# A change to a kernel

A Trainium2 kernel in Tile for eight cores. Each change is traced through the code before it is run; then its result is given, and at the end why.

## The inputs

From the reference program:

~~~python
D_MODEL = 1024
BATCH = 1
SEQ = 512
DEPTH = 2
N_MIXERS = 2
N_SSD_LAYERS = (DEPTH + 1) // 2
N_DSA_LAYERS = DEPTH // 2
EPS = 1e-6
SSD_EXPAND = 2
SSD_D_INNER = SSD_EXPAND * D_MODEL
SSD_HEAD_DIM = 64
SSD_HEADS = SSD_D_INNER // SSD_HEAD_DIM
SSD_GROUPS = 8
SSD_HEADS_PER_GROUP = SSD_HEADS // SSD_GROUPS
SSD_STATE = 128
SSD_CONV = 4
SSD_CHUNK = 128
SSD_GN = SSD_GROUPS * SSD_STATE
SSD_CONV_DIM = SSD_D_INNER + 2 * SSD_GN
SSD_PROJ = SSD_D_INNER + SSD_CONV_DIM + SSD_HEADS
ATT_HEADS = 16
ATT_KV_HEADS = 4
ATT_Q_PER_KV = ATT_HEADS // ATT_KV_HEADS
ATT_HEAD_DIM = 64
IDX_HEADS = 8
IDX_HEAD_DIM = 64
TOPK_MAX = 256
Q_BLOCK = 128
DSA_Q_END = ATT_HEADS * ATT_HEAD_DIM
DSA_K_END = DSA_Q_END + ATT_KV_HEADS * ATT_HEAD_DIM
DSA_V_END = DSA_K_END + ATT_KV_HEADS * ATT_HEAD_DIM
DSA_QI_END = DSA_V_END + IDX_HEADS * IDX_HEAD_DIM
DSA_KI_END = DSA_QI_END + IDX_HEAD_DIM
DSA_PROJ = DSA_KI_END + IDX_HEADS
MOE_GROUPS = 4
MOE_EXPERTS_PER_GROUP = 4
MOE_TOPK = 2
~~~

The reference program's inputs, by name, type and shape, before any split over the cores:

~~~text
x: bfloat16 [1, 512, 1024]
c: bfloat16 [1, 1024]
ada_w: bfloat16 [2, 1024, 6144]
ada_b: bfloat16 [2, 6144]
norm_mix: bfloat16 [2, 1024]
norm_ffn: bfloat16 [2, 1024]
ssd_w_in: bfloat16 [1, 1024, 6176]
ssd_conv_w: bfloat16 [1, 4, 4096]
ssd_conv_b: bfloat16 [1, 4096]
ssd_dt_bias: bfloat16 [1, 32]
ssd_a_log: bfloat16 [1, 32]
ssd_d: bfloat16 [1, 32]
ssd_norm: bfloat16 [1, 2048]
ssd_w_out: bfloat16 [1, 2048, 1024]
dsa_w_in: bfloat16 [1, 1024, 2120]
dsa_q_norm: bfloat16 [1, 64]
dsa_k_norm: bfloat16 [1, 64]
dsa_w_out: bfloat16 [1, 1024, 1024]
moe_w_group: bfloat16 [2, 1024, 4]
moe_b_group: bfloat16 [2, 4]
moe_w_expert: bfloat16 [2, 1024, 16]
moe_b_expert: bfloat16 [2, 16]
moe_w1: bfloat16 [2, 16, 1024, 256]
moe_w3: bfloat16 [2, 16, 1024, 256]
moe_w2: bfloat16 [2, 16, 256, 1024]
~~~

## The kernel

This version passes the check below. Parts that the changes do not touch are left out, as marked.

~~~python
import concourse.bass as bass
from concourse import mybir
from concourse.masks import make_identity
F32 = mybir.dt.float32
BF = mybir.dt.bfloat16
F16 = mybir.dt.float16
I32 = mybir.dt.int32
AF = mybir.ActivationFunctionType
ALU = mybir.AluOpType
AX = mybir.AxisListType
G8 = [list(range(8))]
EPS = 1e-6
NEG = -1e30
def input_shard_spec():
    e8 = ("core_a", "core_b", "hbm")
    return {
        "ada_w": (None, None, e8),
        "ada_b": (None, e8),
        "moe_w1": (None, e8, None, None),
        "moe_w3": (None, e8, None, None),
        "moe_w2": (None, e8, None, None),
    }
def kernel(tc, ins, outs):
    nc = tc.nc
    V, S, PE, GP, SY = nc.vector, nc.scalar, nc.tensor, nc.gpsimd, nc.sync
    out = outs[0]
    pid = nc.partition_id()
    def mm(o, l, r, start, stop):
        PE.matmul(o, l, r, start=start, stop=stop)
    def bc(cc, d, s, p, q):
        kind, p = p
        return cc.remote_dma_broadcast_einops(d, s, remote_sem=cc.sems[q], sizes={"a": 16} if "(c a)" in p else None, **{kind: p})
    def gather(dst, src, pat):
        with tc.collective(replica_groups=G8, shared_outs=[d for d in dst], sems=1) as cc:
            tot = 0
            for d, s, p in zip(dst, src, pat):
                tot += bc(cc, d, s, p, 0)
            cc.wait_inc(cc.sems[0], tot, acquire=[d for d in dst])
    from contextlib import ExitStack
    with ExitStack() as es:
        cst = es.enter_context(tc.sbuf_pool(name="cst", bufs=1))
        ps = es.enter_context(tc.psum_pool(name="ps", bufs=8))
        def bank(shape, dt=F32):
            return ps.tile(shape, dt, name="bank", tag="bank")
        identf = cst.tile([128, 128], F32, name="identf")
        make_identity(nc, identf[:])
        identb = cst.tile([128, 128], BF, name="identb")
        V.tensor_copy(identb[:], identf[:])
        ones = cst.tile([128, 128], F32, name="ones")
        V.memset(ones[:], 1.0)
        blk = cst.tile([128, 128], F32, name="blk")
# ... lines 52 to 54 left out
        one2 = cst.tile([1, 2], BF, name="one2")
        V.memset(one2[:], 0.0)
        V.memset(one2[:, 0:1], 1.0)
        onek = cst.tile([1, 128], BF, name="onek")
        V.memset(onek[:], 1.0)
        oner = cst.tile([1, 64], BF, name="oner")
        V.memset(oner[:], 1.0)
        sel = cst.tile([4, 512], F32, name="sel")
        GP.memset(sel[:], 1.0)
        GP.affine_select(out=sel[:], in_=sel[:], pattern=[[1, 512]], compare_op=ALU.is_ge, fill=0.0, base=0, channel_multiplier=-128)
        GP.affine_select(out=sel[:], in_=sel[:], pattern=[[-1, 512]], compare_op=ALU.is_ge, fill=0.0, base=127, channel_multiplier=128)
        maskn = cst.tile([128, 4, 128], BF, name="maskn")
        GP.memset(maskn[:], 0.0)
        GP.affine_select(out=maskn[:], in_=maskn[:], pattern=[[0, 4], [1, 128]], compare_op=ALU.is_ge, fill=NEG, base=0, channel_multiplier=-1)
        dsel = cst.tile([128, 128], F32, name="dsel")
        V.tensor_add(dsel[:, 0:64], identf[:, 0:64], identf[:, 64:128])
        V.tensor_copy(dsel[:, 64:128], dsel[:, 0:64])
        maskb = cst.tile([128, 512], F32, name="maskb")
        x0T = cst.tile([128, 8, 64], F32, name="x0T")
        x1T = cst.tile([128, 8, 64], F32, name="x1T")
        modA = [cst.tile([128, 8, 6], F32, name=f"modA{i}") for i in range(2)]
        vT = cst.tile([128, 40], F32, name="vT")
        aM = [cst.tile([128, 8], F32, name=f"aM{i}") for i in range(4)]
        wr = [cst.tile([128, 8, 20], BF, name=f"wr{i}") for i in range(2)]
        br = [cst.tile([1, 20], BF, name=f"br{i}") for i in range(2)]
        qn = cst.tile([128, 2], F32, name="qn")
        wp = es.enter_context(tc.sbuf_pool(name="wp", bufs=1))
        w1 = wp.tile([128, 2, 8, 256], BF, name="w1")
        w3 = wp.tile([128, 2, 8, 256], BF, name="w3")
        w2 = wp.tile([128, 2, 2, 1024], BF, name="w2")
        def load_moe(i, eng):
            for e in range(2):
                eng.dma_start(out=w1[:, e], in_=ins["moe_w1"][i, e].rearrange("(k p) f -> p k f", p=128))
                eng.dma_start(out=w3[:, e], in_=ins["moe_w3"][i, e].rearrange("(k p) f -> p k f", p=128))
            for e in range(2):
                eng.dma_start(out=w2[:, e], in_=ins["moe_w2"][i, e].rearrange("(f p) d -> p f d", p=128))
        def mod(i, j):
            return modA[i][:].rearrange("p r j -> p (r j)")[:, 8 * j:8 * j + 8]
        def rsqrt(y, v, tmp):
            V.tensor_scalar(y.bitcast(I32), v.bitcast(I32), -0.5, 1595932665.0, ALU.mult, ALU.add)
            for a, b in ((-0.703952253, 0.703952253 * 2.38924456), (-0.5, 1.5)):
                V.tensor_mul(tmp, y, y)
                V.scalar_tensor_tensor(tmp, tmp, a, v, ALU.mult, ALU.mult)
                V.scalar_tensor_tensor(y, tmp, b, y, ALU.add, ALU.mult)
        pAg = tc.sbuf_pool(name="pA", bufs=1)
        pA = pAg.__enter__()
        t = lambda shape, dt, name, **k: pA.tile(shape, dt, name=name, **k)
        vrow = t([40, 128], BF, "vrow")
        SY.dma_start(out=vrow[0:8, :], in_=ins["c"][0].rearrange("(k p) -> k p", p=128))
        x_sb = t([128, 4, 1024], BF, "x_sb", tag="xsb")
# ... lines 105 to 109 left out
        def load_ada(i):
            for h in range(2):
                SY.dma_start(out=adaw[i][:, 4 * h:4 * h + 4], in_=ins["ada_w"][i].rearrange("(k p) n -> p k n", p=128)[:, 4 * h:4 * h + 4])
# ... lines 113 to 129 left out
        for tt, (base, w) in enumerate([(0, 256), (128, 256), (2048, 128), (3072, 128)]):
# ... lines 131 to 150 left out
        def warm(n, l, r):
            p = bank([128, 512])
            for _ in range(n):
                mm(p[0:l.shape[1], :], l, r, True, True)
        tp = bank([128, 512], BF)
        PE.transpose(tp[:, 0:8], vrow[0:8, :], identb[0:8, 0:8])
        cond = t([128, 8], F32, "cond")
        S.activation(cond[:], tp[:, 0:8], AF.Silu)
        chl = t([128, 8, 2], BF, "chl")
        V.tensor_copy(chl[:, :, 0], cond[:])
        V.tensor_sub(chl[:, :, 1], cond[:], chl[:, :, 0])
        def ada(i):
            p = bank([128, 6, 2, 2])
            for h in range(2):
                for j in range(6):
                    for k in range(4 * h, 4 * h + 4):
                        mm(p[:, j, h, :], adaw[i][:, k, 128 * j:128 * j + 128], chl[:, k, :], k % 4 == 0, h == 0 and k == 3)
                    if h == 1:
                        mm(p[:, j, h, :], adab[:, i, 128 * j:128 * j + 128], one2[:], False, True)
            m = cst.tile([128, 6], F32, name=f"mloc{i}")
            V.tensor_reduce(m[:], p[:].rearrange("p j h q -> p j (h q)"), axis=AX.X, op=ALU.add)
            gather([modA[i][:]], [m[:]], [("repeat", "R p f -> S p R f")])
            V.scalar_tensor_tensor(aM[2 * i][:], mod(i, 1), 1.0, vT[:, 8 + 8 * i:16 + 8 * i], ALU.add, ALU.mult)
            V.scalar_tensor_tensor(aM[2 * i + 1][:], mod(i, 4), 1.0, vT[:, 24 + 8 * i:32 + 8 * i], ALU.add, ALU.mult)
        tp = bank([128, 512], BF)
        PE.transpose(tp[:, 0:40], vrow[:], identb[0:40, 0:40])
        V.tensor_copy(vT[:], tp[:, 0:40])
        ada(0)
        ss = t([128, 4], F32, "ss")
        junks = t([128, 2, 1024], BF, "junks", tag="Xd")
        for c in range(4):
            junk = junks[:, c % 2]
            if c % 2:
                V.tensor_tensor_reduce(junk, x_sb[:, c, :], x_sb[:, c, :], 1.0, 0.0, ALU.mult, ALU.add, ss[:, c:c + 1])
            else:
                S.activation(junk, x_sb[:, c, :], AF.Square, accum_out=ss[:, c:c + 1])
        V.tensor_scalar(ss[:], ss[:], 1.0 / 1024, EPS, ALU.mult, ALU.add)
        rs = t([128, 4], F32, "rs")
        rtmp = t([128, 4], F32, "rtmp")
        def bcast_rstd(ss, rs):
            rsqrt(rs[:], ss[:], rtmp[:])
            rbp = bank([128, 512])
            for c in range(4):
                dg = t([128, 128], F32, "dg", bufs=4)
                V.tensor_scalar(dg[:], identf[:], rs[:, c:c + 1], None, ALU.mult)
                mm(rbp[:, 128 * c:128 * c + 128], ones[:], dg[:], True, True)
            return rbp
        def xtr(k):
            tp = bank([128, 512], BF)
            for c in range(4):
                PE.transpose(tp[:, 128 * c:128 * c + 128], x_sb[:, c, 128 * k:128 * k + 128], identb[:])
            return tp
        tps = [xtr(k) for k in range(4)]
        rbp = bcast_rstd(ss, rs)
        rb = t([128, 512], F32, "rb")
        V.tensor_copy(rb[:], rbp[:])
        warm(3, identf[:], rb[:])
        hh = t([128, 8, 2, 512], BF, "hh")
        xr = [t([128, 4, 512], F32, f"xr{q}", tag=f"xr{q}") for q in range(2)]
        for k in range(4):
            V.tensor_mul(xr[0][:, k, :], tps[k][:], rb[:])
        for k in range(4, 8):
            V.tensor_mul(xr[1][:, k - 4, :], xtr(k)[:], rb[:])
        for k in range(8):
            h32 = t([128, 512], F32, "h32", bufs=3)
            S.activation(h32[:], xr[k // 4][:, k % 4, :], AF.Identity, bias=mod(0, 0)[:, k:k + 1], scale=aM[0][:, k:k + 1])
            V.tensor_copy(hh[:, k, 0, :], h32[:])
            (GP if k % 2 else V).tensor_sub(hh[:, k, 1, :], h32[:], hh[:, k, 0, :])
        def projs(cols):
            out = [bank([128, 512]) for _ in cols]
            for k in range(8):
                for p, (c0, w) in zip(out, cols):
                    for q in range(2):
                        mm(p[0:w, :], wi[:, k, c0:c0 + w], hh[:, k, q, :], k == 0 and q == 0, k == 7 and q == 1)
            return out
        pdt, pB_, pC_ = projs([(768, 4), (512, 128), (640, 128)])
        tp = bank([128, 512], BF)
        PE.transpose(tp[:, 0:20], crow[:], identb[0:20, 0:20])
        cT = t([128, 20], F32, "cT")
        V.tensor_copy(cT[:], tp[:, 0:20])
# ... lines 231 to 238 left out
        dskip = t([128, 4], F32, "dskip")
# ... lines 240 to 248 left out
        Acs = t([4, 512], F32, "Acs")
        for c in range(4):
            V.tensor_tensor_scan(Acs[:, 128 * c:128 * c + 128], ones[0:4, :], dA[:, 128 * c:128 * c + 128], 0.0, ALU.mult, ALU.add)
        def conv(tt, p, dst):
            u = t([128, 515], F32, "u", bufs=2)
            V.memset(u[:, 0:3], 0.0)
            S.copy(u[:, 3:515], p[:])
            acc = t([128, 512], F32, "acc", bufs=2)
            V.tensor_scalar(acc[:], u[:, 0:512], cT[:, 4 * tt:4 * tt + 1], cT[:, 16 + tt:17 + tt], ALU.mult, ALU.add)
            for j in range(1, 4):
                V.scalar_tensor_tensor(acc[:], u[:, j:j + 512], cT[:, 4 * tt + j:4 * tt + j + 1], acc[:], ALU.mult, ALU.add)
            S.activation(dst, acc[:], AF.Silu)
        BT = t([128, 512], F32, "BT")
        CT = t([128, 512], F32, "CT")
        xs = t([128, 2, 512], F32, "xs")
        conv(2, pB_, BT[:])
        conv(3, pC_, CT[:])
        px = projs([(256, 128)]) + projs([(384, 128)])
        conv(0, px[0], xs[:, 0, :])
        conv(1, px[1], xs[:, 1, :])
        tcp = bank([128, 2, 4, 4])
        for c in range(4):
            PE.transpose(tcp[:, 0, c, :], dtT[:, 128 * c:128 * c + 128], identf[0:4, 0:4])
            PE.transpose(tcp[:, 1, c, :], Acs[:, 128 * c:128 * c + 128], identf[0:4, 0:4])
        cols = t([128, 2, 4, 4], F32, "cols")
        V.tensor_copy(cols[:], tcp[:])
        ncol = t([128, 4, 4], F32, "ncol")
        V.tensor_scalar(ncol[:], tcp[:, 1], -1.0, None, ALU.mult)
        Dm = t([128, 4, 4, 128], F32, "Dm", tag="xr1")
        ce = t([128, 3, 4, 4], F32, "ce")
        for j in range(4):
            p = bank([128, 512])
            mm(p[:], sel[:, 128 * j:128 * j + 128], Acs[:], True, False)
            mm(p[:], identb[:], maskn[:].rearrange("p c l -> p (c l)"), False, True)
            V.tensor_copy(ce[:, 0, :, j], p[:].rearrange("p (c l) -> p c l", c=4)[:, :, 127])
            for c in range(4):
                S.activation(Dm[:, c, j, :], p[:, 128 * c:128 * c + 128], AF.Exp, bias=ncol[:, c, j:j + 1])
        V.tensor_add(ce[:, 1], ce[:, 0], ncol[:])
        V.tensor_copy(ce[:, 2], cols[:, 1])
        S.activation(ce[:], ce[:], AF.Exp)
        chd, decE, eA = ce[:, 0], ce[:, 1], ce[:, 2]
        szt = t([128, 4, 256], F32, "szt")
        def zproj(cp):
            p = bank([128, 2, 256])
            for cc_ in range(2):
                c = 2 * cp + cc_
                for k in range(8):
                    for q in range(2):
                        mm(p[:, cc_, :], hh[:, k, q, 128 * c:128 * c + 128], wi[:, k, 0:256], k == 0 and q == 0, k == 7 and q == 1)
            S.activation(szt[:, 2 * cp:2 * cp + 2, :], p[:], AF.Silu)
        zproj(0)
        cb = bank([128, 4, 128])
        for c in range(4):
            mm(cb[:, c, :], BT[:, 128 * c:128 * c + 128], CT[:, 128 * c:128 * c + 128], True, True)
        for c in range(4):
            V.tensor_mul(Dm[:, c], Dm[:, c], cb[:, c, :].unsqueeze(1).to_broadcast([128, 4, 128]))
        bp = bank([128, 4, 128])
        for c in range(4):
            PE.transpose(bp[:, c, :], BT[:, 128 * c:128 * c + 128], identf[:])
        Bt = t([128, 4, 128], F32, "Bt")
        S.copy(Bt[:], bp[:])
        Xd = t([128, 4, 4, 64], F32, "Xd", tag="Xd")
        Xe = t([128, 4, 4, 64], F32, "Xe", tag="Xe")
        XD = t([128, 4, 4, 64], F32, "XD", tag="xr0")
        for cp in range(2):
            xp = bank([128, 2, 4, 64])
            for cc_ in range(2):
# ... lines 316 to 321 left out
            for c in (2 * cp, 2 * cp + 1):
                if c < 3:
                    GP.tensor_mul(Xe[:, c], Xd[:, c], decE[:, c, :].unsqueeze(2).to_broadcast([128, 4, 64]))
        for c in range(4):
            GP.tensor_mul(XD[:, c], XD[:, c], dskip[:].unsqueeze(2).to_broadcast([128, 4, 64]))
        prev = t([128, 4, 4, 64], F32, "prev", tag="prev")
        for c in range(3):
            sp = bank([128, 256])
# ... lines 330 to 333 left out
            else:
                V.tensor_mul(prev[:, c + 1], prev[:, c], chd[:, c, :].unsqueeze(2).to_broadcast([128, 4, 64]))
                V.tensor_add(prev[:, c + 1], prev[:, c + 1], spv)
        zproj(1)
        tp = bank([128, 512], BF)
        for k in range(8):
            PE.transpose(tp[:, 64 * k:64 * k + 64], xo[:, 128 * k:128 * k + 128], identb[0:64, 0:64])
        S.copy(x0T[:].rearrange("p k t -> p (k t)"), tp[:])
        y2 = t([128, 4, 256], F32, "y2", tag="xsb")
        sqj = t([128, 256], F32, "sqj")
        for c in range(4):
            yb = bank([128, 2, 256])
            for j in range(4):
                mm(yb[:, 0, 64 * j:64 * j + 64], Dm[:, c, j, :], Xd[:, c, j, :], True, True)
            if c:
                mm(yb[:, 1, :], CT[:, 128 * c:128 * c + 128], prev[:, c].rearrange("p j d -> p (j d)"), True, True)
                V.tensor_mul(y2[:, c].rearrange("p (j d) -> p j d", j=4), yb[:, 1, :].rearrange("p (j d) -> p j d", j=4), eA[:, c, :].unsqueeze(2).to_broadcast([128, 4, 64]))
                V.tensor_add(XD[:, c].rearrange("p j d -> p (j d)"), XD[:, c].rearrange("p j d -> p (j d)"), y2[:, c])
            V.tensor_add(y2[:, c], yb[:, 0, :], XD[:, c].rearrange("p j d -> p (j d)"))
            V.tensor_mul(y2[:, c], y2[:, c], szt[:, c])
            S.activation(sqj[:], y2[:, c], AF.Square, accum_out=ss[:, c:c + 1])
        V.tensor_scalar(ss[:], ss[:], 1.0 / 256, EPS, ALU.mult, ALU.add)
        rsqrt(rs[:], ss[:], rtmp[:])
        yT = [bank([128, 512]) for _ in range(2)]
        for c in range(4):
            V.scalar_tensor_tensor(y2[:, c], y2[:, c], rs[:, c:c + 1], nwb[:], ALU.mult, ALU.mult)
# ... lines 360 to 369 left out
        pc = cst.tile([128, 1], I32, name="pc")
        GP.iota(pc[:], pattern=[[0, 1]], base=0, channel_multiplier=1)
        io = t([128, 1024], I32, "io", tag="prev")[:, 0:624]
        GP.iota(io, pattern=[[1, 624]], base=-112, channel_multiplier=0)
# ... lines 374 to 383 left out
        V.tensor_scalar(iof[:, 0:624], iof[:, 0:624], pf[:, 2:3], NEG, ALU.is_gt, ALU.mult)
        V.tensor_copy(maskb[:], iof[:, bass.ds(112 - pid * 16, 512)])
        gather([yrecv[:].rearrange("p r t h i -> p r (t h i)")], [ysend[:].rearrange("p s t h i -> p s (t h i)")], [("rearrange", "R p S f -> S p R f")])
        ada(1)
        hsq = cst.tile([128, 8, 64], F32, name="hsq")
        hxa = cst.tile([128, 8, 64], F32, name="hxa")
        hsp = cst.tile([128, 4, 64], F32, name="hsp")
        def stat(x, a, pc, p):
            s = slice(2 * pc, 2 * pc + 2)
            S.activation(hsq[:, s], x[:, s], AF.Square)
            GP.tensor_mul(hxa[:, s], x[:, s], a[:, s].unsqueeze(2).to_broadcast([128, 2, 64]))
            V.tensor_add(hsp[:, pc], hsq[:, 2 * pc], hsq[:, 2 * pc + 1])
            mm(p[:], ones[:], hsp[:, pc], pc == 0, pc == 3)
# ... lines 397 to 410 left out
        t2 = lambda shape, dt, name, **k: pB.tile(shape, dt, name=name, **k)
        wd = t2([128, 8, 2120], BF, "wd")
        wo = t2([128, 8, 1024], BF, "wo")
        def gate(dst, src):
            V.tensor_copy(dst, src)
        def load_dsa(src):
            gate(wd[0:1, :, 0], src[0:1, 0:8])
            gate(wo[0:1, :, 0], src[0:1, 0:8])
            for q in range(4):
                SY.dma_start(out=wd[:, 2 * q:2 * q + 2], in_=ins["dsa_w_in"][0].rearrange("(k p) n -> p k n", p=128)[:, 2 * q:2 * q + 2])
            for b in range(2):
                SY.dma_start(out=wo[:, 4 * b:4 * b + 4], in_=ins["dsa_w_out"][0].rearrange("(k p) n -> p k n", p=128)[:, 4 * b:4 * b + 4])
        def make_h(p, sh, hl):
            v = t2([128, 64], F32, "hv")
            r = t2([128, 64], F32, "hr")
            tm = t2([128, 64], F32, "htm")
            V.tensor_scalar(v[:], p[:], 1.0 / 1024, EPS, ALU.mult, ALU.add)
            rsqrt(r[:], v[:], tm[:])
            for f in range(2):
                s = slice(4 * f, 4 * f + 4)
                V.tensor_mul(hsq[:, s], hxa[:, s], r[:].unsqueeze(1).to_broadcast([128, 4, 64]))
            for f in range(2):
                s = slice(4 * f, 4 * f + 4)
                V.tensor_add(hsq[:, s], hsq[:, s], sh[:, s].unsqueeze(2).to_broadcast([128, 4, 64]))
                S.copy(hl[:, 0, s, :], hsq[:, s])
            for f in range(2):
                s = slice(4 * f, 4 * f + 4)
                V.tensor_sub(hl[:, 1, s, :], hsq[:, s], hl[:, 0, s, :])
        def moe(i, hst):
            hl = t2([128, 2, 8, 64], F16, "hl", bufs=2)
            make_h(hst, mod(i, 3), hl)
            hall = t2([128, 2, 8, 4, 64], F16, "hall")
            with tc.collective(replica_groups=G8, shared_outs=[hall[:, 0], hall[:, 1]], sems=2) as cc:
                inc = [bc(cc, hall[:, f].rearrange("p r k t -> p r (k t)"), hl[:, 0, 4 * f:4 * f + 4, :].rearrange("p k t -> p (k t)"), ("repeat", "R p f -> S p R f"), f) for f in range(2)]
                for f in range(2):
                    cc.wait_inc(cc.sems[f], inc[f], acquire=[hall[:, f]])
            rp = bank([64, 20])
            for k in range(8):
                for q in range(2):
# ... lines 450 to 471 left out
            S.activation(cm2[:], el[:].rearrange("p g e -> p (g e)"), AF.Exp, bias=nv)
            V.tensor_scalar(cm[:], el[:].rearrange("p g e -> p (g e)"), mxs[:, 1:2], gs, ALU.is_ge, ALU.mult)
            V.tensor_mul(cm[:], cm[:], cm2[:])
            ctp = bank([16, 64])
            PE.transpose(ctp[:], cm[:], identf[0:64, 0:64])
            cs = t2([16, 64], F32, "cs")
            V.tensor_copy(cs[:], ctp[:])
            cr = t2([2, 8, 64], F32, "cr")
            gather([cr[:]], [cs[:]], [("rearrange", "R (S e) t -> S e R t")])
            if i == 0:
                load_dsa(cr[:, 0, :])
            hid = t2([128, 2, 2, 512], F16, "hid")
            cb = []
            for e in range(2):
                for f in range(2):
                    pp = []
                    for w in (w1, w3):
                        p = bank([128, 512])
                        for k in range(8):
                            mm(p[:], w[:, e, k, 128 * f:128 * f + 128], hall[:, k // 4, :, k % 4, :], k == 0, k == 7)
                        pp.append(p)
                    s = t2([128, 512], F32, "s", tag="s", bufs=4)
                    S.activation(s[:], pp[0][:], AF.Silu)
                    if not cb:
                        for ee in range(2):
                            cbp = bank([128, 512])
                            mm(cbp[:], sel[0:2, 128 * ee:128 * ee + 128], cr[:].rearrange("e r t -> e (r t)"), True, True)
                            c_ = t2([128, 512], F32, f"cb{ee}")
                            S.copy(c_[:], cbp[:])
                            cb.append(c_)
                    GP.tensor_mul(s[:], s[:], cb[e][:])
                    V.tensor_mul(hid[:, e, f, :], s[:], pp[1][:])
            return hid
        def moe_out(i, hid, odt, sink):
            osend = [t2([128, 8, 2, 64], odt, f"osend{q}") for q in range(4)]
            orecv = [t2([128, 8, 2, 64], odt, f"orecv{q}") for q in range(4)]
            with tc.collective(replica_groups=G8, shared_outs=[o[:] for o in orecv], sems=4) as cc:
                inc = []
                for pc in range(4):
                    for dd in range(2):
                        d = 2 * pc + dd
                        p = bank([128, 512])
                        n = 0
                        for e in range(2):
                            for f in range(2):
                                mm(p[:], w2[:, e, f, 128 * d:128 * d + 128], hid[:, e, f, :], n == 0, n == 3)
                                n += 1
                        o, pv = osend[pc][:, :, dd, :], p[:].rearrange("p (r t) -> p r t", r=8)
                        if d % 2:
                            S.activation(o, pv, AF.Copy, scale=mod(i, 5)[:, d:d + 1])
                        else:
                            V.tensor_scalar(o, pv, mod(i, 5)[:, d:d + 1], None, ALU.mult)
                    inc.append(bc(cc, orecv[pc][:].rearrange("p r d t -> p r (d t)"), osend[pc][:].rearrange("p s d t -> p s (d t)"), ("rearrange", "R p S f -> S p R f"), pc))
                for pc in range(4):
                    cc.wait_inc(cc.sems[pc], inc[pc], acquire=[orecv[pc][:]])
            for pc in range(4):
                sink(pc, orecv[pc])
        hid = moe(0, hst)
        hst = bank([128, 64])
        def sink0(pc, o):
            osum = t2([128, 2, 64], F32, "osum", bufs=2)
            V.tensor_reduce(osum[:], o[:].rearrange("p r d t -> p d t r"), axis=AX.X, op=ALU.add)
            V.tensor_add(x0T[:, 2 * pc:2 * pc + 2], osum[:], x1T[:, 2 * pc:2 * pc + 2])
            stat(x0T, aM[2], pc, hst)
        moe_out(0, hid, F32, sink0)
        hl = t2([128, 2, 8, 64], F16, "hl", bufs=2)
        make_h(hst, mod(1, 0), hl)
        def pj(o, cols_ap):
            for k in range(8):
                for q in range(2):
                    mm(o, cols_ap(k), hl[:, q, k, :], k == 0 and q == 0, k == 7 and q == 1)
# ... lines 543 to 584 left out
            for q in range(2):
                mm(vp[:], hl[:, q, k, :], wd[:, k, 1280:1536], k == 0 and q == 0, k == 7 and q == 1)
        qsq = t2([128, 10, 64], F32, "qsq")
        kv_ = t2([128, 2, 64], F32, "kv_")
        kr = t2([128, 2, 64], F32, "kr")
        ktm = t2([128, 2, 64], F32, "ktm")
        S.activation(qsq[:, 8:10, :], kp[:], AF.Square)
        kss = bank([128, 2, 64])
        mm(kss[:], blk[:], qsq[:, 8:10, :], True, True)
        vs = t2([64, 256], BF, "vs")
        S.copy(vs[:], vp[:])
        V.tensor_scalar(kv_[:], kss[:], 1.0 / 64, EPS, ALU.mult, ALU.add)
        rsqrt(kr[:], kv_[:], ktm[:])
        kpk16 = t2([128, 2, 2, 64], F16, "kpk16")
        for b in range(2):
            h = slice(64 * b, 64 * b + 64)
# ... lines 601 to 612 left out
        qss = bank([128, 8])
        for kv in range(4):
            mm(qss[:, 2 * kv:2 * kv + 2], qsq[:, 2 * kv:2 * kv + 2, :].rearrange("p u t -> p (u t)"), blk[:, 0:128:64], True, True)
        rq = t2([128, 3, 8], F32, "rq")
        scf = t2([128, 512], F32, "scf")
        V.tensor_add(scf[:], scp[:], maskb[:])
        tk = t2([128, 256], F32, "tk")
        V.tensor_copy(tk[0:64, :], scf[0:64, 0:256])
        V.tensor_copy(tk[64:128, :], scf[64:128, 256:512])
        V.tensor_scalar(rq[:, 1], qss[:], 1.0 / 64, EPS, ALU.mult, ALU.add)
        rsqrt(rq[:, 0], rq[:, 1], rq[:, 2])
        sall = t2([128, 8, 512], F32, "sall", tag="sall")
        k16 = kall[:]
        for kv in range(4):
# ... lines 627 to 635 left out
        L = t2([128, 128], F32, "L")
# ... lines 637 to 665 left out
        on = t2([128, 8, 64], BF, "on")
        V.tensor_mul(on[:], ov[:], st[:, 2, :].unsqueeze(2).to_broadcast([128, 8, 64]))
        tp = bank([128, 4, 128], BF)
# ... lines 669 to 680 left out
                d = 2 * pc + dd
                V.scalar_tensor_tensor(x1T[:, d, :], po[:, dd, :], mod(1, 2)[:, d:d + 1], x0T[:, d, :], ALU.mult, ALU.add)
            stat(x1T, aM[3], pc, hst)
        hid = moe(1, hst)
        ob = t2([64, 8, 128], BF, "ob")
        fin = {}
        def sink1(pc, o):
            p = bank([64, 2, 128])
            for dd in range(2):
                mm(p[:, dd, :], x1T[:, 2 * pc + dd, :], identf[:], True, False)
                for r in range(8):
                    mm(p[:, dd, :], o[:, r, dd, :], identb[:], False, r == 7)
            V.tensor_copy(ob[:, 2 * pc:2 * pc + 2, :], p[:])
        moe_out(1, hid, BF, sink1)
        oall = t2([128, 8, 1024], BF, "oall", tag="sall")[0:64]
        gather([oall], [ob[:].rearrange("p k d -> p (k d)")], [("repeat", "R p f -> S p R f")])
        ow = out[0].rearrange("(c R a) d -> c a R d", c=4, R=8)
        for c in range(4):
            SY.dma_start(out=ow[c], in_=oall[16 * c:16 * c + 16])
~~~

## The check

Each version is built for the chip and then run in the instruction-level simulator with its race detector on. The run must end, and the outputs must be finite and agree with the reference within bounds. A version can fail by a data race, a semaphore race, a deadlock, NaN or inf, wrong values, a read of memory that it has not written, or a refusal by the build. The simulator fills memory that was never written with NaN and refuses most reads of bytes that still belong to an earlier tile. Tile gives a tile its slot at its first write; tiles of one tag take their slots in the order in which the code first writes them, while other ready work may be reordered; a deadlock over slots is found when the kernel is built. The race detector takes semaphore waits and drains, with what follows from them, as order. Queue order serves between TensorE's matmuls and transposes, except in the row-tile case below; on another engine it does not order a compute instruction's write after an earlier compute instruction's read, whatever the distance. It also counts as data races, when nothing orders them, two engines on one PSUM bank and 32-partition quadrant, reads included; two matmuls from different row tiles of one tiling mode into one bank and quadrant; and two Pool instructions in which different Q7 cores both read or both write the same 16 partitions, the cores being counted from each operand's start partition. A wait on an engine's compute instruction covers its earlier compute instructions. Most reads of SBUF or PSUM bytes last written under another tensor's name are refused, padding included.

## Change 1, to the kernel above

~~~diff
--- before.py
+++ after.py
@@ -8,6 +8,7 @@
 AF = mybir.ActivationFunctionType
 ALU = mybir.AluOpType
 AX = mybir.AxisListType
+ET = mybir.EngineType
 G8 = [list(range(8))]
 EPS = 1e-6
 NEG = -1e30
@@ -43,9 +44,11 @@
         def bank(shape, dt=F32):
             return ps.tile(shape, dt, name="bank", tag="bank")
         identf = cst.tile([128, 128], F32, name="identf")
+        identb = cst.tile([128, 128], BF, name="identb")
+        make_identity(nc, identb[:])
         make_identity(nc, identf[:])
-        identb = cst.tile([128, 128], BF, name="identb")
-        V.tensor_copy(identb[:], identf[:])
+        epsc = cst.tile([128, 1], F32, name="epsc")
+        V.memset(epsc[:], EPS)
         ones = cst.tile([128, 128], F32, name="ones")
         V.memset(ones[:], 1.0)
         blk = cst.tile([128, 128], F32, name="blk")
@@ -63,9 +66,9 @@
         GP.memset(sel[:], 1.0)
         GP.affine_select(out=sel[:], in_=sel[:], pattern=[[1, 512]], compare_op=ALU.is_ge, fill=0.0, base=0, channel_multiplier=-128)
         GP.affine_select(out=sel[:], in_=sel[:], pattern=[[-1, 512]], compare_op=ALU.is_ge, fill=0.0, base=127, channel_multiplier=128)
-        maskn = cst.tile([128, 4, 128], BF, name="maskn")
-        GP.memset(maskn[:], 0.0)
-        GP.affine_select(out=maskn[:], in_=maskn[:], pattern=[[0, 4], [1, 128]], compare_op=ALU.is_ge, fill=NEG, base=0, channel_multiplier=-1)
+        tri = cst.tile([128, 128], F32, name="tri")
+        GP.memset(tri[:], 1.0)
+        GP.affine_select(out=tri[:], in_=tri[:], pattern=[[1, 128]], compare_op=ALU.is_ge, fill=0.0, base=0, channel_multiplier=-1)
         dsel = cst.tile([128, 128], F32, name="dsel")
         V.tensor_add(dsel[:, 0:64], identf[:, 0:64], identf[:, 64:128])
         V.tensor_copy(dsel[:, 64:128], dsel[:, 0:64])
@@ -90,12 +93,9 @@
                 eng.dma_start(out=w2[:, e], in_=ins["moe_w2"][i, e].rearrange("(f p) d -> p f d", p=128))
         def mod(i, j):
             return modA[i][:].rearrange("p r j -> p (r j)")[:, 8 * j:8 * j + 8]
-        def rsqrt(y, v, tmp):
-            V.tensor_scalar(y.bitcast(I32), v.bitcast(I32), -0.5, 1595932665.0, ALU.mult, ALU.add)
-            for a, b in ((-0.703952253, 0.703952253 * 2.38924456), (-0.5, 1.5)):
-                V.tensor_mul(tmp, y, y)
-                V.scalar_tensor_tensor(tmp, tmp, a, v, ALU.mult, ALU.mult)
-                V.scalar_tensor_tensor(y, tmp, b, y, ALU.add, ALU.mult)
+        def rsqrt(y, v, n):
+            S.activation(y, v, AF.Sqrt, bias=epsc[0:y.shape[0], :], scale=1.0 / n)
+            V.reciprocal(y, y)
         pAg = tc.sbuf_pool(name="pA", bufs=1)
         pA = pAg.__enter__()
         t = lambda shape, dt, name, **k: pA.tile(shape, dt, name=name, **k)
@@ -151,7 +151,9 @@
         def warm(n, l, r):
             p = bank([128, 512])
             for _ in range(n):
-                mm(p[0:l.shape[1], :], l, r, True, True)
+                mm(p[0:l.shape[1], 0:r.shape[1]], l, r, True, True)
+        msg = tc.manual_schedule(engines={ET.PE, ET.DVE})
+        msg.__enter__()
         tp = bank([128, 512], BF)
         PE.transpose(tp[:, 0:8], vrow[0:8, :], identb[0:8, 0:8])
         cond = t([128, 8], F32, "cond")
@@ -159,7 +161,28 @@
         chl = t([128, 8, 2], BF, "chl")
         V.tensor_copy(chl[:, :, 0], cond[:])
         V.tensor_sub(chl[:, :, 1], cond[:], chl[:, :, 0])
-        def ada(i):
+        ss = t([128, 4], F32, "ss")
+        junks = t([128, 2, 1024], BF, "junks", tag="Xd")
+        for c in range(4):
+            junk = junks[:, c % 2]
+            if c % 2:
+                V.tensor_tensor_reduce(junk, x_sb[:, c, :], x_sb[:, c, :], 1.0, 0.0, ALU.mult, ALU.add, ss[:, c:c + 1])
+            else:
+                S.activation(junk, x_sb[:, c, :], AF.Square, accum_out=ss[:, c:c + 1])
+        rs = t([128, 4], F32, "rs")
+        def bcast_rstd(ss, rs):
+            rsqrt(rs[:], ss[:], 1024)
+            rbp = bank([128, 512])
+            for c in range(4):
+                dg = t([128, 128], F32, "dg", bufs=4)
+                V.tensor_scalar(dg[:], identf[:], rs[:, c:c + 1], None, ALU.mult)
+                mm(rbp[:, 128 * c:128 * c + 128], ones[:], dg[:], True, True)
+            return rbp
+        tps = [bank([128, 2, 512], BF) for k in range(4)]
+        for k in range(8):
+            for c in range(4):
+                PE.transpose(tps[k // 2][:, k % 2, 128 * c:128 * c + 128], x_sb[:, c, 128 * k:128 * k + 128], identb[:])
+        def ada_mm(i):
             p = bank([128, 6, 2, 2])
             for h in range(2):
                 for j in range(6):
@@ -170,49 +193,25 @@
             m = cst.tile([128, 6], F32, name=f"mloc{i}")
             V.tensor_reduce(m[:], p[:].rearrange("p j h q -> p j (h q)"), axis=AX.X, op=ALU.add)
             gather([modA[i][:]], [m[:]], [("repeat", "R p f -> S p R f")])
+        def ada_fin(i):
             V.scalar_tensor_tensor(aM[2 * i][:], mod(i, 1), 1.0, vT[:, 8 + 8 * i:16 + 8 * i], ALU.add, ALU.mult)
             V.scalar_tensor_tensor(aM[2 * i + 1][:], mod(i, 4), 1.0, vT[:, 24 + 8 * i:32 + 8 * i], ALU.add, ALU.mult)
         tp = bank([128, 512], BF)
         PE.transpose(tp[:, 0:40], vrow[:], identb[0:40, 0:40])
         V.tensor_copy(vT[:], tp[:, 0:40])
-        ada(0)
-        ss = t([128, 4], F32, "ss")
-        junks = t([128, 2, 1024], BF, "junks", tag="Xd")
-        for c in range(4):
-            junk = junks[:, c % 2]
-            if c % 2:
-                V.tensor_tensor_reduce(junk, x_sb[:, c, :], x_sb[:, c, :], 1.0, 0.0, ALU.mult, ALU.add, ss[:, c:c + 1])
-            else:
-                S.activation(junk, x_sb[:, c, :], AF.Square, accum_out=ss[:, c:c + 1])
-        V.tensor_scalar(ss[:], ss[:], 1.0 / 1024, EPS, ALU.mult, ALU.add)
-        rs = t([128, 4], F32, "rs")
-        rtmp = t([128, 4], F32, "rtmp")
-        def bcast_rstd(ss, rs):
-            rsqrt(rs[:], ss[:], rtmp[:])
-            rbp = bank([128, 512])
-            for c in range(4):
-                dg = t([128, 128], F32, "dg", bufs=4)
-                V.tensor_scalar(dg[:], identf[:], rs[:, c:c + 1], None, ALU.mult)
-                mm(rbp[:, 128 * c:128 * c + 128], ones[:], dg[:], True, True)
-            return rbp
-        def xtr(k):
-            tp = bank([128, 512], BF)
-            for c in range(4):
-                PE.transpose(tp[:, 128 * c:128 * c + 128], x_sb[:, c, 128 * k:128 * k + 128], identb[:])
-            return tp
-        tps = [xtr(k) for k in range(4)]
+        ada_mm(0)
         rbp = bcast_rstd(ss, rs)
-        rb = t([128, 512], F32, "rb")
+        rb = t([128, 512], F32, "rb", tag="BT")
         V.tensor_copy(rb[:], rbp[:])
-        warm(3, identf[:], rb[:])
         hh = t([128, 8, 2, 512], BF, "hh")
         xr = [t([128, 4, 512], F32, f"xr{q}", tag=f"xr{q}") for q in range(2)]
+        warm(8, identb[:], x_sb[:, 3, 0:512])
         for k in range(4):
-            V.tensor_mul(xr[0][:, k, :], tps[k][:], rb[:])
-        for k in range(4, 8):
-            V.tensor_mul(xr[1][:, k - 4, :], xtr(k)[:], rb[:])
+            V.tensor_mul(xr[k // 2][:, 2 * (k % 2):2 * (k % 2) + 2, :], tps[k][:], rb[:].unsqueeze(1).to_broadcast([128, 2, 512]))
+            if k == 1:
+                ada_fin(0)
         for k in range(8):
-            h32 = t([128, 512], F32, "h32", bufs=3)
+            h32 = t([128, 512], F32, "h32", tag="h32", bufs=3)
             S.activation(h32[:], xr[k // 4][:, k % 4, :], AF.Identity, bias=mod(0, 0)[:, k:k + 1], scale=aM[0][:, k:k + 1])
             V.tensor_copy(hh[:, k, 0, :], h32[:])
             (GP if k % 2 else V).tensor_sub(hh[:, k, 1, :], h32[:], hh[:, k, 0, :])
@@ -224,6 +223,7 @@
                         mm(p[0:w, :], wi[:, k, c0:c0 + w], hh[:, k, q, :], k == 0 and q == 0, k == 7 and q == 1)
             return out
         pdt, pB_, pC_ = projs([(768, 4), (512, 128), (640, 128)])
+        msg.__exit__(None, None, None)
         tp = bank([128, 512], BF)
         PE.transpose(tp[:, 0:20], crow[:], identb[0:20, 0:20])
         cT = t([128, 20], F32, "cT")
@@ -249,23 +249,29 @@
         Acs = t([4, 512], F32, "Acs")
         for c in range(4):
             V.tensor_tensor_scan(Acs[:, 128 * c:128 * c + 128], ones[0:4, :], dA[:, 128 * c:128 * c + 128], 0.0, ALU.mult, ALU.add)
-        def conv(tt, p, dst):
+        def conv(tt, p, dst, E):
             u = t([128, 515], F32, "u", bufs=2)
             V.memset(u[:, 0:3], 0.0)
             S.copy(u[:, 3:515], p[:])
-            acc = t([128, 512], F32, "acc", bufs=2)
-            V.tensor_scalar(acc[:], u[:, 0:512], cT[:, 4 * tt:4 * tt + 1], cT[:, 16 + tt:17 + tt], ALU.mult, ALU.add)
-            for j in range(1, 4):
-                V.scalar_tensor_tensor(acc[:], u[:, j:j + 512], cT[:, 4 * tt + j:4 * tt + j + 1], acc[:], ALU.mult, ALU.add)
+            acc = t([128, 512], F32, "acc", tag="acc", bufs=2)
+            if E is V:
+                V.tensor_scalar(acc[:], u[:, 0:512], cT[:, 4 * tt:4 * tt + 1], cT[:, 16 + tt:17 + tt], ALU.mult, ALU.add)
+                for j in range(1, 4):
+                    V.scalar_tensor_tensor(acc[:], u[:, j:j + 512], cT[:, 4 * tt + j:4 * tt + j + 1], acc[:], ALU.mult, ALU.add)
+            else:
+                for j in range(4):
+                    tap = acc if j == 0 else t([128, 512], F32, "tap", tag="h32", bufs=3)
+                    S.activation(tap[:], u[:, j:j + 512], AF.Identity, scale=cT[:, 4 * tt + j:4 * tt + j + 1], bias=cT[:, 16 + tt:17 + tt] if j == 0 else 0.0)
+                    if j:
+                        GP.tensor_add(acc[:], acc[:], tap[:])
             S.activation(dst, acc[:], AF.Silu)
-        BT = t([128, 512], F32, "BT")
+        BT = t([128, 512], F32, "BT", tag="BT")
         CT = t([128, 512], F32, "CT")
         xs = t([128, 2, 512], F32, "xs")
-        conv(2, pB_, BT[:])
-        conv(3, pC_, CT[:])
-        px = projs([(256, 128)]) + projs([(384, 128)])
-        conv(0, px[0], xs[:, 0, :])
-        conv(1, px[1], xs[:, 1, :])
+        conv(2, pB_, BT[:], V)
+        conv(3, pC_, CT[:], GP)
+        px = projs([(256, 128)])
+        conv(0, px[0], xs[:, 0, :], V)
         tcp = bank([128, 2, 4, 4])
         for c in range(4):
             PE.transpose(tcp[:, 0, c, :], dtT[:, 128 * c:128 * c + 128], identf[0:4, 0:4])
@@ -275,18 +281,23 @@
         ncol = t([128, 4, 4], F32, "ncol")
         V.tensor_scalar(ncol[:], tcp[:, 1], -1.0, None, ALU.mult)
         Dm = t([128, 4, 4, 128], F32, "Dm", tag="xr1")
-        ce = t([128, 3, 4, 4], F32, "ce")
+        ce = t([128, 2, 4, 4], F32, "ce")
+        expA = t([128, 4, 512], F32, "expA", tag="xr0")
+        ap = [bank([128, 512]) for _ in range(4)]
         for j in range(4):
-            p = bank([128, 512])
-            mm(p[:], sel[:, 128 * j:128 * j + 128], Acs[:], True, False)
-            mm(p[:], identb[:], maskn[:].rearrange("p c l -> p (c l)"), False, True)
+            mm(ap[j][:], sel[:, 128 * j:128 * j + 128], Acs[:], True, True)
+            S.activation(expA[:, j, :], ap[j][:], AF.Exp)
+            p = ap[j]
             V.tensor_copy(ce[:, 0, :, j], p[:].rearrange("p (c l) -> p c l", c=4)[:, :, 127])
             for c in range(4):
-                S.activation(Dm[:, c, j, :], p[:, 128 * c:128 * c + 128], AF.Exp, bias=ncol[:, c, j:j + 1])
+                V.tensor_scalar(Dm[:, c, j, :], p[:, 128 * c:128 * c + 128], ncol[:, c, j:j + 1], 0.0, ALU.add, ALU.min)
+        for c in range(4):
+            S.activation(Dm[:, c], Dm[:, c], AF.Exp)
         V.tensor_add(ce[:, 1], ce[:, 0], ncol[:])
-        V.tensor_copy(ce[:, 2], cols[:, 1])
-        S.activation(ce[:], ce[:], AF.Exp)
-        chd, decE, eA = ce[:, 0], ce[:, 1], ce[:, 2]
+        S.activation(ce[:, 0:2], ce[:, 0:2], AF.Exp)
+        chd, decE = ce[:, 0], ce[:, 1]
+        px = projs([(384, 128)])
+        conv(1, px[0], xs[:, 1, :], V)
         szt = t([128, 4, 256], F32, "szt")
         def zproj(cp):
             p = bank([128, 2, 256])
@@ -297,11 +308,15 @@
                         mm(p[:, cc_, :], hh[:, k, q, 128 * c:128 * c + 128], wi[:, k, 0:256], k == 0 and q == 0, k == 7 and q == 1)
             S.activation(szt[:, 2 * cp:2 * cp + 2, :], p[:], AF.Silu)
         zproj(0)
+        for j in range(4):
+            GP.tensor_mul(expA[:, j, 128:512], expA[:, j, 128:512], CT[:, 128:512])
         cb = bank([128, 4, 128])
         for c in range(4):
             mm(cb[:, c, :], BT[:, 128 * c:128 * c + 128], CT[:, 128 * c:128 * c + 128], True, True)
-        for c in range(4):
-            V.tensor_mul(Dm[:, c], Dm[:, c], cb[:, c, :].unsqueeze(1).to_broadcast([128, 4, 128]))
+        cbm = t([128, 4, 128], F32, "cbm", tag="acc", bufs=2)
+        V.tensor_mul(cbm[:], cb[:], tri[:].unsqueeze(1).to_broadcast([128, 4, 128]))
+        for c in range(4):
+            V.tensor_mul(Dm[:, c], Dm[:, c], cbm[:, c, :].unsqueeze(1).to_broadcast([128, 4, 128]))
         bp = bank([128, 4, 128])
         for c in range(4):
             PE.transpose(bp[:, c, :], BT[:, 128 * c:128 * c + 128], identf[:])
@@ -309,7 +324,7 @@
         S.copy(Bt[:], bp[:])
         Xd = t([128, 4, 4, 64], F32, "Xd", tag="Xd")
         Xe = t([128, 4, 4, 64], F32, "Xe", tag="Xe")
-        XD = t([128, 4, 4, 64], F32, "XD", tag="xr0")
+        XD = t([128, 4, 4, 64], F32, "XD", tag="XD")
         for cp in range(2):
             xp = bank([128, 2, 4, 64])
             for cc_ in range(2):
@@ -322,8 +337,7 @@
             for c in (2 * cp, 2 * cp + 1):
                 if c < 3:
                     GP.tensor_mul(Xe[:, c], Xd[:, c], decE[:, c, :].unsqueeze(2).to_broadcast([128, 4, 64]))
-        for c in range(4):
-            GP.tensor_mul(XD[:, c], XD[:, c], dskip[:].unsqueeze(2).to_broadcast([128, 4, 64]))
+        zproj(1)
         prev = t([128, 4, 4, 64], F32, "prev", tag="prev")
         for c in range(3):
             sp = bank([128, 256])
@@ -334,26 +348,24 @@
             else:
                 V.tensor_mul(prev[:, c + 1], prev[:, c], chd[:, c, :].unsqueeze(2).to_broadcast([128, 4, 64]))
                 V.tensor_add(prev[:, c + 1], prev[:, c + 1], spv)
-        zproj(1)
         tp = bank([128, 512], BF)
         for k in range(8):
             PE.transpose(tp[:, 64 * k:64 * k + 64], xo[:, 128 * k:128 * k + 128], identb[0:64, 0:64])
         S.copy(x0T[:].rearrange("p k t -> p (k t)"), tp[:])
+        for c in range(4):
+            GP.tensor_mul(XD[:, c], XD[:, c], dskip[:].unsqueeze(2).to_broadcast([128, 4, 64]))
         y2 = t([128, 4, 256], F32, "y2", tag="xsb")
         sqj = t([128, 256], F32, "sqj")
         for c in range(4):
-            yb = bank([128, 2, 256])
+            yb = bank([128, 256])
             for j in range(4):
-                mm(yb[:, 0, 64 * j:64 * j + 64], Dm[:, c, j, :], Xd[:, c, j, :], True, True)
-            if c:
-                mm(yb[:, 1, :], CT[:, 128 * c:128 * c + 128], prev[:, c].rearrange("p j d -> p (j d)"), True, True)
-                V.tensor_mul(y2[:, c].rearrange("p (j d) -> p j d", j=4), yb[:, 1, :].rearrange("p (j d) -> p j d", j=4), eA[:, c, :].unsqueeze(2).to_broadcast([128, 4, 64]))
-                V.tensor_add(XD[:, c].rearrange("p j d -> p (j d)"), XD[:, c].rearrange("p j d -> p (j d)"), y2[:, c])
-            V.tensor_add(y2[:, c], yb[:, 0, :], XD[:, c].rearrange("p j d -> p (j d)"))
-            V.tensor_mul(y2[:, c], y2[:, c], szt[:, c])
+                mm(yb[:, 64 * j:64 * j + 64], identf[:], XD[:, c, j, :], True, False)
+                mm(yb[:, 64 * j:64 * j + 64], Dm[:, c, j, :], Xd[:, c, j, :], False, c == 0)
+                if c:
+                    mm(yb[:, 64 * j:64 * j + 64], expA[:, j, 128 * c:128 * c + 128], prev[:, c, j, :], False, True)
+            V.tensor_mul(y2[:, c], yb[:], szt[:, c])
             S.activation(sqj[:], y2[:, c], AF.Square, accum_out=ss[:, c:c + 1])
-        V.tensor_scalar(ss[:], ss[:], 1.0 / 256, EPS, ALU.mult, ALU.add)
-        rsqrt(rs[:], ss[:], rtmp[:])
+        rsqrt(rs[:], ss[:], 256)
         yT = [bank([128, 512]) for _ in range(2)]
         for c in range(4):
             V.scalar_tensor_tensor(y2[:, c], y2[:, c], rs[:, c:c + 1], nwb[:], ALU.mult, ALU.mult)
@@ -384,7 +396,8 @@
         V.tensor_scalar(iof[:, 0:624], iof[:, 0:624], pf[:, 2:3], NEG, ALU.is_gt, ALU.mult)
         V.tensor_copy(maskb[:], iof[:, bass.ds(112 - pid * 16, 512)])
         gather([yrecv[:].rearrange("p r t h i -> p r (t h i)")], [ysend[:].rearrange("p s t h i -> p s (t h i)")], [("rearrange", "R p S f -> S p R f")])
-        ada(1)
+        ada_mm(1)
+        ada_fin(1)
         hsq = cst.tile([128, 8, 64], F32, name="hsq")
         hxa = cst.tile([128, 8, 64], F32, name="hxa")
         hsp = cst.tile([128, 4, 64], F32, name="hsp")
@@ -421,29 +434,27 @@
             for b in range(2):
                 SY.dma_start(out=wo[:, 4 * b:4 * b + 4], in_=ins["dsa_w_out"][0].rearrange("(k p) n -> p k n", p=128)[:, 4 * b:4 * b + 4])
         def make_h(p, sh, hl):
-            v = t2([128, 64], F32, "hv")
             r = t2([128, 64], F32, "hr")
-            tm = t2([128, 64], F32, "htm")
-            V.tensor_scalar(v[:], p[:], 1.0 / 1024, EPS, ALU.mult, ALU.add)
-            rsqrt(r[:], v[:], tm[:])
+            rsqrt(r[:], p[:], 1024)
             for f in range(2):
                 s = slice(4 * f, 4 * f + 4)
+                b = sh[:, s].unsqueeze(2).to_broadcast([128, 4, 64])
                 V.tensor_mul(hsq[:, s], hxa[:, s], r[:].unsqueeze(1).to_broadcast([128, 4, 64]))
+                V.tensor_add(hl[:, 0, s, :], hsq[:, s], b)
             for f in range(2):
                 s = slice(4 * f, 4 * f + 4)
-                V.tensor_add(hsq[:, s], hsq[:, s], sh[:, s].unsqueeze(2).to_broadcast([128, 4, 64]))
-                S.copy(hl[:, 0, s, :], hsq[:, s])
-            for f in range(2):
-                s = slice(4 * f, 4 * f + 4)
-                V.tensor_sub(hl[:, 1, s, :], hsq[:, s], hl[:, 0, s, :])
+                b = sh[:, s].unsqueeze(2).to_broadcast([128, 4, 64])
+                (GP if f else V).tensor_add(hsq[:, s], hsq[:, s], b)
+                (GP if f else V).tensor_sub(hl[:, 1, s, :], hsq[:, s], hl[:, 0, s, :])
         def moe(i, hst):
             hl = t2([128, 2, 8, 64], F16, "hl", bufs=2)
             make_h(hst, mod(i, 3), hl)
-            hall = t2([128, 2, 8, 4, 64], F16, "hall")
-            with tc.collective(replica_groups=G8, shared_outs=[hall[:, 0], hall[:, 1]], sems=2) as cc:
-                inc = [bc(cc, hall[:, f].rearrange("p r k t -> p r (k t)"), hl[:, 0, 4 * f:4 * f + 4, :].rearrange("p k t -> p (k t)"), ("repeat", "R p f -> S p R f"), f) for f in range(2)]
+            warm(3, identf[:], hxa[:, 0:4].rearrange("p k t -> p (k t)"))
+            hall = [t2([128, 8, 4, 64], F16, f"hall{f}") for f in range(2)]
+            with tc.collective(replica_groups=G8, shared_outs=[h[:] for h in hall], sems=2) as cc:
+                inc = [bc(cc, hall[f][:].rearrange("p r k t -> p r (k t)"), hl[:, 0, 4 * f:4 * f + 4, :].rearrange("p k t -> p (k t)"), ("repeat", "R p f -> S p R f"), f) for f in range(2)]
                 for f in range(2):
-                    cc.wait_inc(cc.sems[f], inc[f], acquire=[hall[:, f]])
+                    cc.wait_inc(cc.sems[f], inc[f], acquire=[hall[f][:]])
             rp = bank([64, 20])
             for k in range(8):
                 for q in range(2):
@@ -472,35 +483,42 @@
             S.activation(cm2[:], el[:].rearrange("p g e -> p (g e)"), AF.Exp, bias=nv)
             V.tensor_scalar(cm[:], el[:].rearrange("p g e -> p (g e)"), mxs[:, 1:2], gs, ALU.is_ge, ALU.mult)
             V.tensor_mul(cm[:], cm[:], cm2[:])
-            ctp = bank([16, 64])
-            PE.transpose(ctp[:], cm[:], identf[0:64, 0:64])
-            cs = t2([16, 64], F32, "cs")
-            V.tensor_copy(cs[:], ctp[:])
             cr = t2([2, 8, 64], F32, "cr")
-            gather([cr[:]], [cs[:]], [("rearrange", "R (S e) t -> S e R t")])
-            if i == 0:
-                load_dsa(cr[:, 0, :])
+            def comb():
+                ctp = bank([16, 64])
+                PE.transpose(ctp[:], cm[:], identf[0:64, 0:64])
+                cs = t2([16, 64], F32, "cs")
+                V.tensor_copy(cs[:], ctp[:])
+                gather([cr[:]], [cs[:]], [("rearrange", "R (S e) t -> S e R t")])
+                if i == 0:
+                    load_dsa(cr[:, 0, :])
             hid = t2([128, 2, 2, 512], F16, "hid")
             cb = []
+            def finish(e, f, s, p):
+                GP.tensor_mul(s[:], s[:], cb[e][:])
+                V.tensor_mul(hid[:, e, f, :], s[:], p[:])
             for e in range(2):
                 for f in range(2):
-                    pp = []
-                    for w in (w1, w3):
-                        p = bank([128, 512])
-                        for k in range(8):
-                            mm(p[:], w[:, e, k, 128 * f:128 * f + 128], hall[:, k // 4, :, k % 4, :], k == 0, k == 7)
-                        pp.append(p)
+                    pp = [bank([128, 512]) for _ in range(2)]
+                    for kh in (range(0, 4), range(4, 8)):
+                        for p, w in zip(pp, (w1, w3)):
+                            for k in kh:
+                                mm(p[:], w[:, e, k, 128 * f:128 * f + 128], hall[k // 4][:, :, k % 4, :], k == 0, k == 7)
                     s = t2([128, 512], F32, "s", tag="s", bufs=4)
                     S.activation(s[:], pp[0][:], AF.Silu)
-                    if not cb:
+                    if (e, f) == (0, 0):
+                        comb()
+                        first = (s, pp[1])
+                        continue
+                    if (e, f) == (0, 1):
                         for ee in range(2):
                             cbp = bank([128, 512])
                             mm(cbp[:], sel[0:2, 128 * ee:128 * ee + 128], cr[:].rearrange("e r t -> e (r t)"), True, True)
                             c_ = t2([128, 512], F32, f"cb{ee}")
                             S.copy(c_[:], cbp[:])
                             cb.append(c_)
-                    GP.tensor_mul(s[:], s[:], cb[e][:])
-                    V.tensor_mul(hid[:, e, f, :], s[:], pp[1][:])
+                        finish(0, 0, *first)
+                    finish(e, f, s, pp[1])
             return hid
         def moe_out(i, hid, odt, sink):
             osend = [t2([128, 8, 2, 64], odt, f"osend{q}") for q in range(4)]
@@ -526,6 +544,8 @@
                     cc.wait_inc(cc.sems[pc], inc[pc], acquire=[orecv[pc][:]])
             for pc in range(4):
                 sink(pc, orecv[pc])
+        msg = tc.manual_schedule(engines={ET.PE})
+        msg.__enter__()
         hid = moe(0, hst)
         hst = bank([128, 64])
         def sink0(pc, o):
@@ -534,6 +554,7 @@
             V.tensor_add(x0T[:, 2 * pc:2 * pc + 2], osum[:], x1T[:, 2 * pc:2 * pc + 2])
             stat(x0T, aM[2], pc, hst)
         moe_out(0, hid, F32, sink0)
+        msg.__exit__(None, None, None)
         hl = t2([128, 2, 8, 64], F16, "hl", bufs=2)
         make_h(hst, mod(1, 0), hl)
         def pj(o, cols_ap):
@@ -585,16 +606,13 @@
             for q in range(2):
                 mm(vp[:], hl[:, q, k, :], wd[:, k, 1280:1536], k == 0 and q == 0, k == 7 and q == 1)
         qsq = t2([128, 10, 64], F32, "qsq")
-        kv_ = t2([128, 2, 64], F32, "kv_")
         kr = t2([128, 2, 64], F32, "kr")
-        ktm = t2([128, 2, 64], F32, "ktm")
         S.activation(qsq[:, 8:10, :], kp[:], AF.Square)
         kss = bank([128, 2, 64])
         mm(kss[:], blk[:], qsq[:, 8:10, :], True, True)
         vs = t2([64, 256], BF, "vs")
         S.copy(vs[:], vp[:])
-        V.tensor_scalar(kv_[:], kss[:], 1.0 / 64, EPS, ALU.mult, ALU.add)
-        rsqrt(kr[:], kv_[:], ktm[:])
+        rsqrt(kr[:], kss[:], 64)
         kpk16 = t2([128, 2, 2, 64], F16, "kpk16")
         for b in range(2):
             h = slice(64 * b, 64 * b + 64)
@@ -619,8 +637,7 @@
         tk = t2([128, 256], F32, "tk")
         V.tensor_copy(tk[0:64, :], scf[0:64, 0:256])
         V.tensor_copy(tk[64:128, :], scf[64:128, 256:512])
-        V.tensor_scalar(rq[:, 1], qss[:], 1.0 / 64, EPS, ALU.mult, ALU.add)
-        rsqrt(rq[:, 0], rq[:, 1], rq[:, 2])
+        rsqrt(rq[:, 0], qss[:], 64)
         sall = t2([128, 8, 512], F32, "sall", tag="sall")
         k16 = kall[:]
         for kv in range(4):
@@ -681,6 +698,8 @@
                 d = 2 * pc + dd
                 V.scalar_tensor_tensor(x1T[:, d, :], po[:, dd, :], mod(1, 2)[:, d:d + 1], x0T[:, d, :], ALU.mult, ALU.add)
             stat(x1T, aM[3], pc, hst)
+        msg = tc.manual_schedule(engines={ET.PE})
+        msg.__enter__()
         hid = moe(1, hst)
         ob = t2([64, 8, 128], BF, "ob")
         fin = {}
@@ -692,6 +711,7 @@
                     mm(p[:, dd, :], o[:, r, dd, :], identb[:], False, r == 7)
             V.tensor_copy(ob[:, 2 * pc:2 * pc + 2, :], p[:])
         moe_out(1, hid, BF, sink1)
+        msg.__exit__(None, None, None)
         oall = t2([128, 8, 1024], BF, "oall", tag="sall")[0:64]
         gather([oall], [ob[:].rearrange("p k d -> p (k d)")], [("repeat", "R p f -> S p R f")])
         ow = out[0].rearrange("(c R a) d -> c a R d", c=4, R=8)
~~~

### Trace

1. Hunks in diff order.
 - `identb` is built by `make_identity` instead of a copy; `epsc` [128,1] is new; `maskn` gives way to `tri` [128,128] F32.
 - `rsqrt(y, v, n)` becomes a ScalarE Sqrt plus `V.reciprocal`.
 - `warm` slices its output. `manual_schedule` fixes the PE and DVE order over the prologue.
 - `tps` becomes four two-block banks; `ada` is split; `rb` takes tag `BT`; `h32` has an explicit tag.
 - `conv` gains a ScalarE/GP path using `tap` (tag `h32`).
 - `expA` takes tag `xr0`, `XD` its own tag, `cbm` tag `acc`; `ce` shrinks to two planes; `zproj(1)` and the `XD` scaling move.
 - `yb` accumulates three terms per head.
 - `make_h` uses V and GP; `hall` becomes two tiles; `comb` and `finish` reorder `moe`; PE manual schedules wrap both `moe`/`moe_out` pairs.
 - The norms of k and q use the new `rsqrt`.

2. Constants and `rsqrt`. Is each new read preceded by a write? `V.memset(epsc[:], EPS)` fills all 128 rows before `bias=epsc[0:y.shape[0], :]`. The function gives 1/sqrt(v/n + EPS), and the old `ss*1/1024+EPS` line is gone, so EPS is added once. Calls use 1024, 256, 1024, 64 and 64, the old divisors. The PSUM inputs `p`, `kss` and `qss` go to ScalarE, which may read PSUM. Sqrt then VectorE reciprocal is the combination that the Trainium skill's ScalarE page recommends. `rq[:, 1]` and `rq[:, 2]` lose their writers; the visible use was scratch, and later lines are not all printed.

3. Prologue banks, eight slots, in first-write order: cond `tp` 0; `tps` 1 to 4; vT `tp` 5; ada `p` 6; `rbp` 7; `warm` the ninth. Does the ninth wait for something behind it? Slot 0 is released by the Silu read of `tp[:, 0:8]`, which precedes everything. `projs` needs three more: slots 5, 6 and 7 come free after the vT copy, `tensor_reduce` and `V.tensor_copy(rb[:], rbp[:])`, all earlier in DVE order. `tps` holds its slots only until the four multiplies. No cycle in slots.

4. Fixed DVE order: `chl` copies, two reduces, vT copy, `m` reduce, reciprocal, four `dg`, `rb`, multiplies k=0,1, `ada_fin(0)`, multiplies 2,3, then the `hh` work. `ada_fin(0)` waits for the gather, whose source `m` is already reduced, and other cores run the same order. `h32` k=3 waits for k=0's slot, freed by the copy and subtraction, which need nothing from k=3. The order closes.

5. Transpose indexing: block k goes to `tps[k // 2][:, k % 2]`, two times 512 bf16, 2048 bytes, one bank. The multiply for k=0 writes `xr[0]` 0:2; k=1 `xr[0]` 2:4; k=3 `xr[1]` 2:4, blocks 6 and 7. The reader `xr[k // 4][:, k % 4]` finds block 7 at `xr[1]` index 3. Each multiply has one PSUM input. The transposes do not accumulate, so their bit clearing costs nothing.

6. Tags. `rb` then `BT`, both 2 KiB: `rb`'s last read is the k=3 multiply, ahead of any `BT` write through `hh` and `projs`. `xr[0]` then `expA`, 8 KiB each; `xr[1]` then `Dm`. `acc`, two slots: convs 2, 3, 0, 1, then `cbm`; conv 1 is written before `cbm` in the code, and each `acc` ends in a Silu read. `tap` follows eight `h32` tiles. Space: `XD` adds 4 KiB, while `rb` and `maskn` shrink by more than half of that; growth is small.

7. `conv(3, ..., GP)`: j=0 writes `acc` with scale `cT[:, 12]`, bias `cT[:, 19]`; j=1 to 3 write `tap` with `cT[:, 13..15]`, bias 0.0, and GP adds. All operands of GP are SBUF tiles starting at partition 0, so each core keeps its own partitions, and column 19 is the last of 20. Same sum as before.

8. Decay. `ap[j]` is exp'd by ScalarE and read by VectorE: do they collide on the bank? Both accesses are to one tile, and same-bank accesses of two engines within it are serialized. `Dm` now holds exp(min(A_l - A_s, 0)), finite everywhere; `tri` keeps l - s >= 0, and its zeros replace the mask through `cbm`. For s = l the value is 1, as before. `decE` and `chd` still exponentiate; `eA`'s role passes to `expA`, which is scaled by `CT` for columns 128 to 511. Chunk 0 is never used in the third matmul because of `if c`.

9. `yb`, 1 KiB in one bank: four groups, each opened with start. The Trainium skill's PSUM page says a second opening clears the bits of the whole bank on the quadrants written, so a group still open would lose its partial sum. Could j=1's identity matmul overtake j=0's `Dm` matmul? In the code each group's two or three matmuls are consecutive, and TensorE accesses to one bank of one tile keep queue order. `sink1` in the passing code has the same shape: an identity opening per `dd`, then eight adds. With the order j=0 closed, j=1 opened, finished columns keep their data. For c=0 the group ends at `Dm`; for c=3 at `prev[:, 3]`. `XD` is scaled by `dskip` before its read; its first write lies in lines left out, ahead of the scaling.

10. `make_h`: `hl[:, 0]` gets the F16 rounding of `hsq + b`; then `hsq` takes `b` in place after that read and the residual is formed, GP for f=1. Tile tracks both the in-place write and the halves. All operands are SBUF on GP. `warm(3, ...)` reads `hxa[:, 0:4]`, 256 columns, and writes 256 of its bank; `hxa` is filled by `stat`.

11. `moe` partly left out. `hall[f]` is [128,8,4,64]; the broadcast fills all of it, and `hall[k // 4][:, :, k % 4, :]` gives 8 by 64 columns. `pp` groups interleave only across two banks. Fixed PE order: (0,0) experts, `ctp`, (0,1) experts, two `cbp`, and so on. Held banks: `pp[1]` of (0,0), the pair of (0,1), two `cbp`: five at most, plus passing ones, within eight. `s` has four tiles for four slots. `finish(0, 0, ...)` comes after `cb` is full; (1,0) and (1,1) use `cb[1]`. All four `hid` blocks are written. `cr` is gathered in `comb` before `sel` reads it, and `cm` precedes `ctp`. Is there a PE wait on a later PE instruction? The gather needs only `ctp`, already issued.

12. `moe_out` under PE order: 32 matmuls, evacuations by S and V, then the sink matmuls after the collectives. Nothing waits backward. `hst` gets its slot in `sink0`, after these banks can drain.

13. Weighing: no certain fault was found on the printed lines. The riskiest new access is the shared-bank accumulation in `yb`, closed by consecutive groups kept in TensorE order. Residual doubt rests on left-out lines and the space total. The forecast is a pass.

Verdict before the run: it passes the check (chance of passing: 77 in 100).

### Result

The version passed the check.

## Why change 1 passed

A near version produced NaN or inf:

~~~text
concourse.bass_interp.WorkerFailure: Worker process crashed during simulation: 2 (exit code 1), 3 (exit code 1), 6 (exit code 1)
Worker 2 raised bass_rust.NonfiniteError: dt.float32@bank_564_set:[[512, 128], [1, 128]]_acted has 3522 nonfinite elements, 21.49658203125%
(The other workers' errors are in this exception's `raised`, and on stderr.)
~~~

From that version to this one:

~~~diff
--- before.py
+++ after.py
@@ -291,5 +291,7 @@
             V.tensor_copy(ce[:, 0, :, j], p[:].rearrange("p (c l) -> p c l", c=4)[:, :, 127])
             for c in range(4):
-                S.activation(Dm[:, c, j, :], p[:, 128 * c:128 * c + 128], AF.Exp, bias=ncol[:, c, j:j + 1])
+                V.tensor_scalar(Dm[:, c, j, :], p[:, 128 * c:128 * c + 128], ncol[:, c, j:j + 1], 0.0, ALU.add, ALU.min)
+        for c in range(4):
+            S.activation(Dm[:, c], Dm[:, c], AF.Exp)
         V.tensor_add(ce[:, 1], ce[:, 0], ncol[:])
         S.activation(ce[:, 0:2], ce[:, 0:2], AF.Exp)
@@ -315,5 +317,5 @@
         V.tensor_mul(cbm[:], cb[:], tri[:].unsqueeze(1).to_broadcast([128, 4, 128]))
         for c in range(4):
-            V.scalar_tensor_tensor(Dm[:, c], Dm[:, c], 1.0, cbm[:, c, :].unsqueeze(1).to_broadcast([128, 4, 128]), ALU.min, ALU.mult)
+            V.tensor_mul(Dm[:, c], Dm[:, c], cbm[:, c, :].unsqueeze(1).to_broadcast([128, 4, 128]))
         bp = bank([128, 4, 128])
         for c in range(4):
~~~

The delicate place is the half of the decay block that the old mask covered, where the column of `Dm[:, c, j, :]` is less than its partition. The old code added `maskn` with `NEG` before the exponential. This version drops that mask and multiplies by the 0/1 tile `tri` afterwards, through `cbm`. In that half the exponent `p + ncol` is the difference of two running sums, of the sign that the old mask hid, and it can be large and positive.

The line that keeps it right is `V.tensor_scalar(Dm[:, c, j, :], p[:, 128 * c:128 * c + 128], ncol[:, c, j:j + 1], 0.0, ALU.add, ALU.min)`, which stands before `S.activation(Dm[:, c], Dm[:, c], AF.Exp)`. The exponent is at most 0, the exponential at most 1, and `tri` then zeroes a finite number.

The near version took the exponential first and clamped the result with `ALU.min` against 1.0. The message names a float32 slice of 128 by 128 of a `bank` tile, as an activation has transformed it, with 3522 nonfinite elements, 21.5 percent; that fits `p[:, 128 * c:128 * c + 128]` on its way to one `Dm[:, c, j, :]`, overflowing in the half that the old mask covered. The later minimum came too late, since the simulator refused the activation's nonfinite result itself. The deciding rule, that nonfinite values on the way fail, comes from the check and the message. In the passing kernel before the change, `maskn` protected the same activation.

On a chip. No chip run of this version is shown, and a pass in the simulator leaves that open.

The trace in hindsight. The forecast was right. Step 8 decided it: "exp(min(A_l - A_s, 0)), finite everywhere", with `tri` masking afterwards; the near run confirms that this clamp carries the result. The final step names `yb` as the riskiest access, which the near run does not bear out; the pass settles that accumulation in the simulator, and the space doubt too. Step 2 is wrong on one point: the Trainium skill's ScalarE page gives VectorE's reciprocal first and a Sqrt activation after it, while this `rsqrt` takes the Sqrt first; the value is the same in exact arithmetic, but the page does not recommend this order. Step 9 leaned on left-out lines for the first write of `XD`, step 2 for the unread `rq` planes, and step 11 on the unprinted part of `moe`.

To carry over. When an additive mask before an exponential is replaced by a multiplication after it, check that the exponent is bounded before the exponential in the region to be masked; a clamp on the result does not prevent the overflow.
